# A change to a kernel

A Trainium2 kernel in raw Bass. Each change is traced through the code before it is run; then its result is given, and at the end why.

## The inputs

From the reference program:

~~~python
D_MODEL = 1024
BATCH = 1
SEQ = 256
DEPTH = 1
N_MIXERS = 3
N_LAYERS_A = len(range(0, DEPTH, N_MIXERS))
N_LAYERS_B = len(range(1, DEPTH, N_MIXERS))
N_LAYERS_C = len(range(2, DEPTH, N_MIXERS))
DEEPNORM_ALPHA = (2.0 * DEPTH) ** 0.25
DEEPNORM_BETA = (8.0 * DEPTH) ** -0.25
LN_EPS = 1e-5
A_HEADS = 8
A_HEAD_DIM = D_MODEL // A_HEADS
MOBA_BLOCK = 256
MOBA_TOPK = 3
MOBA_Q_CHUNK = 16
REL_BUCKETS = 32
REL_MAX_DIST = 128
B_GROUPS = 8
B_WIDTH = 2 * D_MODEL
B_CHUNK = 128
C_HEADS = 4
C_KEY_DIM = D_MODEL // 2
C_VAL_DIM = D_MODEL
C_DK = C_KEY_DIM // C_HEADS
C_DV = C_VAL_DIM // C_HEADS
C_GATE_RANK = 16
C_GATE_NORMALIZER = 16.0
C_CHUNK = 64
C_IN_WIDTH = 2 * C_KEY_DIM + 2 * C_VAL_DIM + C_GATE_RANK
N_EXPERTS = 32
TOP_K = 4
D_EXPERT = D_MODEL
SWIGLU_LIMIT = 7.0
SWIGLU_ALPHA = 1.702
MOE_ROW_BLOCK = 128
DEPTH_2 = 2
N_HEADS = 16
HEAD_DIM = D_MODEL // N_HEADS
D_FF = ((8 * D_MODEL // 3 + 127) // 128) * 128
CONV_WIDTH = 3
Q_BLOCK = 128
N_MIXERS_2 = 2
def setup_inputs(seed=0):
    out = dict(first_inputs(seed))
    for name, value in second_inputs(seed + 1).items():
        if name != "x":
            out[name + "_2"] = value
    return out
def setup_inputs(seed=0):
    import zlib
    import numpy as np
    out = dict(_drawn_inputs(seed))
    spreads = {}
    factors = {'moe_b_router': 2.914,
     'moe_b_gate_up': 8.0,
     'moe_b_down': 8.0,
     'g_mix_post_2': 2.725,
     'g_ffn_post_2': 2.899,
     'b_conv_2': 7.984}
    for name, (base, spread) in spreads.items():
        noise = np.random.default_rng([zlib.crc32(name.encode()), seed]).standard_normal(out[name].shape)
        drawn = base * np.exp(spread * noise) if base else spread * noise
        out[name] = __import__('jax').numpy.asarray(drawn.astype(out[name].dtype))
    for name, factor in factors.items():
        out[name] = (out[name] * factor).astype(out[name].dtype)
    return out
~~~

## The kernel

This version passes the check below. Parts that the changes do not touch are left out, as marked.

~~~python
from contextlib import ExitStack
import numpy as np
import concourse.bass as bass
from concourse import mybir
F32 = mybir.dt.float32
BF16 = mybir.dt.bfloat16
I32 = mybir.dt.int32
ALU = mybir.AluOpType
ACT = mybir.ActivationFunctionType
AX_X = mybir.AxisListType.X
P = 128
T = 256
TT = T // P
D = 1024
KD = D // P
HALF = 512
NG = D // P
HD2 = 64
E = 32
TOPK = 4
CAP = 64
MAX_EXTRA = 16
NIT = E + MAX_EXTRA + 1
F = 2816
FT = F // P
BUCKETS = 32
MAX_DIST = 128
ALPHA = 2.0 ** 0.25
LN_EPS = 1e-5
RMS_EPS = 1e-6
LIMIT = 7.0
SWIGLU_ALPHA = 1.702
NEG = -1e30
MODW = 6 * D
MB = 384
NMB = MODW // MB
R_WO, R_ACC, R_STREAM, R_GTG1, R_BMOD = 0, 8192, 14336, 20480, 22528
SLOT = 2048
GU_SLOTS, DN_SLOTS = 8, 4
SLOTS = GU_SLOTS + DN_SLOTS
def bucket_starts():
    exact = BUCKETS // 2
    n = np.arange(T)
    large = exact + (np.log(np.maximum(n, 1).astype(np.float32) / exact)
                     / np.float32(np.log(MAX_DIST / exact)) * (BUCKETS - exact)).astype(np.int32)
    b = np.where(n < exact, n, np.minimum(large, BUCKETS - 1))
    return [int(np.argmax(b == k)) for k in range(BUCKETS)] + [T]
def block_kernel(nc, a, out):
    with ExitStack() as ctx:
        def sb(name, shape, dt=F32):
            return ctx.enter_context(nc.sbuf_tensor(name, shape, dt))
        def sem(name):
            return ctx.enter_context(nc.semaphore(name))
        ds = bass.ds
        R = sb("big", [P, SLOTS * SLOT])
        G = sb("group_weights", [P, 2, 3 * D])
        XA = sb("x_rows", [P, TT, D])
        YB = sb("y_rows", [P, TT, D])
        XT = sb("x_cols", [P, KD, T])
        OT = sb("att_cols", [P, KD, T])
        SC = sb("scratch", [P, 8192])
        LNC = sb("ln_consts", [P, 2, D])
        GTG0 = sb("gate_gain0", [P, 2, D])
        ident = sb("ident", [P, P])
        ones = sb("ones", [P, P])
        ltri = sb("ltri", [P, P])
        ustr = sb("ustrict", [P, P])
        uinc = sb("uinc", [P, P])
# ... lines 69 to 73 left out
        cc = sb("cond_cols", [P, KD])
# ... lines 75 to 81 left out
        PS = ctx.enter_context(nc.psum_tensor("ps", [P, 8, HALF], F32))
# ... lines 83 to 89 left out
        def part(at, n):
            return SC[:, at:at + n]
        qab = part(0, 512).rearrange("p (h t) -> p h t", h=2)
        kab = part(512, 512).rearrange("p (h t) -> p h t", h=2)
        vT = part(1024, 256)
        V = part(1280, 512).rearrange("p (b s d) -> p b s d", b=2, s=2)
        Ssb = part(1792, 768)
        Pr = part(2560, 768)
        PT = part(3328, 768)
# ... lines 99 to 122 left out
        IE = part(7940, NIT)
# ... lines 124 to 145 left out
        vrow = YB
        bias_src = XT[0:8, 0, 0:32]
        bias_row = OT[0:8, 0:2, :].rearrange("p k t -> p (k t)")[:, 0:384]
        lf = part(3328, 32).rearrange("p (t h) -> p t h", t=2)
# ... lines 150 to 152 left out
        ncumR = LNC[0:16, 1, 0:256]
        bias_d = nc.dram_tensor("bias_scratch", [8, P, 384], F32).ap()
        cum_d = nc.dram_tensor("cum_scratch", [16, T], F32).ap()
# ... lines 156 to 162 left out
        bias_loaded = sem("bias_loaded")
        vec_turned = sem("vec_turned")
        vec_ready = sem("vec_ready")
        cond_ready = sem("cond_ready")
        silu_ready = sem("silu_ready")
        lnc_loaded = sem("lnc_loaded")
        xt_turned = sem("xt_turned")
        xt_act = sem("xt_act")
        xt_dve = sem("xt_dve")
        xn_ready = sem("xn_ready")
        ssq_ready = sem("ssq_ready")
        var_ready = sem("var_ready")
        rstd_ready = sem("rstd_ready")
        att_w = [sem(f"att_w{s}") for s in range(2)]
        qkv_done = sem("qkv_done")
        qv_evac = sem("qv_evac")
        k_evac = sem("k_evac")
        v_turned = sem("v_turned")
        v_evac = sem("v_evac")
        sc_done = sem("sc_done")
        max_ready = sem("max_ready")
        exp_ready = sem("exp_ready")
        prob_ready = sem("prob_ready")
        pt_turned = sem("pt_turned")
        pt_evac = sem("pt_evac")
# ... lines 188 to 191 left out
        r_done = sem("r_done")
        at_ready = sem("at_ready")
        mod_w = [sem(f"mod_w{s}") for s in range(2)]
        mod_summed = sem("mod_summed")
# ... lines 196 to 243 left out
        ncum_ready = sem("ncum_ready")
        ncum_written = sem("ncum_written")
        ncum_loaded = sem("ncum_loaded")
        out_stored = sem("out_stored")
        def bank(b, n=HALF, rows=slice(0, P), at=0):
            return PS[rows, b, at:at + n]
        def banks(b, n):
            return PS[:, :, :].rearrange("p b n -> p (b n)")[:, b * HALF:b * HALF + n]
# ... lines 252 to 255 left out
        def bcast(ap):
            return ap.partition_broadcast(P)
        blk = ctx.enter_context(nc.Block())
        @blk.sync
        def _(sp):
            def att_weights(p, g, half, s):
                src = rows_of(w_qkv[p]).rearrange("p k (c n) -> p k c n", c=3)
                for c in range(3):
                    sp.dma_start(G[:, s, c * D:(c + 1) * D].rearrange("p (k n) -> p k n", k=KD),
                                 src[:, :, c, ds(g * P, P)]).then_inc(att_w[s], 16)
            def mod_block(p, m, s):
                sp.dma_start(mstream[s], rows_of(a["w_mod_2"][p])[:, :, ds(m * MB, MB)]).then_inc(mod_w[s], 16)
            def attention_loads(p):
# ... lines 269 to 278 left out
                with sp.Fori(1, NG // 2) as i:
                    for s in range(2):
                        sp.wait_ge(qkv_done, i * 2 + (NG * p + s - 1))
                        att_weights(p, i * 2 + s, i, s)
                        if p < 2:
# ... lines 284 to 300 left out
            def ffn_weights(L, j, s):
                for c, name in enumerate(("w_ffn_gate_2", "w_ffn_up_2")):
                    sp.dma_start(G[:, s, c * D:(c + 1) * D].rearrange("p (k n) -> p k n", k=KD),
                                 rows_of(a[name][L])[:, :, ds(j * P, P)]).then_inc(ffn_w[s], 16)
            def ffn_down(L, j, s):
                sp.dma_start(G[:, s, 2 * D:3 * D], a["w_ffn_down_2"][L][ds(j * P, P), :]).then_inc(ffn_dw[s], 16)
            def ffn_loads(L):
                for s in range(2):
                    sp.wait_ge(qkv_done, NG * (L + 1) + NG - 1 + s)
                    ffn_weights(L, s, s)
                    ffn_down(L, s, s)
                with sp.Fori(1, FT // 2) as i:
                    for s in range(2):
                        sp.wait_ge(fgu_done, i * 2 + (FT * L + s - 1))
                        ffn_weights(L, i * 2 + s, s)
                        sp.wait_ge(fdn_done, i * 2 + (FT * L + s - 1))
                        ffn_down(L, i * 2 + s, s)
            def expert_slot(e, s):
                if s < GU_SLOTS:
                    src = a["moe_w_gate_up"][0, ds(e, 1)].rearrange("a (k p) n -> p (a k) n", p=P)[:, s, :]
                    sp.dma_start(slot[s], src).then_inc(ew[s], 16)
                else:
                    d = s - GU_SLOTS
                    src = a["moe_w_down"][0, ds(e, 1)].rearrange("a (k p) n -> p (a k) n", p=P)[:, 2 * d:2 * d + 2, :]
                    sp.dma_start(slot[s].rearrange("p (k n) -> p k n", k=2), src).then_inc(ew[s], 16)
            sp.dma_start(XA[:, :, :], x_rows).then_inc(x_loaded, 16)
            attention_loads(0)
            sp.wait_ge(qkv_done, NG)
            sp.dma_start(w_rt, rows_of(a["moe_w_router"][0])).then_inc(rt_w, 16)
            sp.wait_ge(mod_summed, NMB)
# ... lines 331 to 361 left out
        def _(pool):
            def triangle(t, inside, outside, pattern, mult, op):
                pool.memset(t[:, :], inside)
                pool.drain()
                pool.affine_select(out=t[:, :], in_=t[:, :], compare_op=op, fill=outside, base=0,
                                   pattern=[[pattern, P]], channel_multiplier=mult)
# ... lines 368 to 379 left out
            pool.memset(tmp2, 0.0).then_inc(consts_ready, 1)
            def to_rstd(t, source, scale, eps):
                pool.tensor_scalar(tmp2[:, t:t + 1], source, scale, eps, ALU.mult, ALU.add)
                pool.drain()
                pool.tensor_tensor(rstd[:, t:t + 1], tmp2[:, t:t + 1], mhalf[:, t:t + 1], ALU.pow)\
                    .then_inc(rstd_ready, 1)
# ... lines 386 to 398 left out
        def _(pe):
            mm = pe.matmul
            def turn_rows(k):
                src = XA if k < 2 else YB
                for t in range(TT):
                    if k == 0:
                        pe.wait_ge(x_loaded, 16)
                    else:
                        pe.wait_ge(xn_ready, TT * (k - 1) + t + 1)
                    for c in range(KD):
                        last = pe.transpose(PS[:, 4 + c // 2, (c % 2) * T + t * P:(c % 2) * T + (t + 1) * P],
                                            src[:, t, c * P:(c + 1) * P], ident[:, :])
                        if t == TT - 1 and c % 2:
                            last.then_inc(xt_turned, 1)
            def qkv(p, g, half, s, before_v):
                pe.wait_ge(att_w[s], half * 48 + (48 * (NG // 2) * p + 48))
                if not (p == 0 and isinstance(g, int) and g == 0):
                    pe.wait_ge(v_evac, g + NG * p)
                w = G[:, s, :].rearrange("p (c k n) -> p c k n", c=3, k=KD)
                for c, (b, at) in enumerate(((0, 0), (1, 0), (0, T))):
                    dst = bank(b, T, at=at)
                    if c == 2:
                        before_v()
                    for k in range(KD):
                        last = mm(dst, w[:, c, k, :], XT[:, k, :], start=(k == 0), stop=(k == KD - 1))
                last.then_inc(qkv_done, 1)
            def turn_vectors():
                pe.wait_ge(vrow_loaded, 16 * 11)
                for L in range(2):
                    pe.transpose(bank(2, 64, at=L * 256), vrow[0:64, L, 0:P], ident[0:64, 0:64])
                    pe.transpose(bank(2, 88, at=L * 256 + 64), vrow[0:88, L, P:2 * P], ident[0:88, 0:88])
                pe.wait_ge(silu_ready, 1)
                pe.transpose(bank(3, 8), vrow[0:8, 0, 2 * P:3 * P], ident[0:8, 0:8]).then_inc(vec_turned, 1)
                pe.wait_ge(cond_ready, 1)
            def turn_v(p, g, s):
                pe.wait_ge(qv_evac, g + (NG * p + 1))
                pe.wait_ge(k_evac, g + (NG * p + 1))
                for t in range(TT):
                    last = pe.transpose(PS[:, 1, T + t * P:T + (t + 1) * P], vT[:, t * P:(t + 1) * P], ident[:, :])
                last.then_inc(v_turned, 1)
            def scores(p, g):
                if p == 0:
                    mm(bank(2, T), qab[:, 0, P:T], kab[:, 0, :], start=True, stop=True)
                    last = mm(bank(2, P, at=T), qab[:, 0, 0:P], kab[:, 0, 0:P], start=True, stop=True)
                elif p == 1:
                    mm(bank(2), kab[:, 0, 0:P], qab[:, :, :], start=True, stop=False, skip_group_check=True)
                    mm(PS[:, 2, :].rearrange("p (h t) -> p h t", h=2)[:, :, 0:P], identb[:, :],
                       mask0[:, :].unsqueeze(1).to_broadcast([P, 2, P]), start=False, stop=True, skip_group_check=True)
                    mm(bank(3, T), kab[:, 0, P:T], qab[:, :, P:T], start=True, stop=False, skip_group_check=True)
                    last = mm(bank(3, T).rearrange("p (h t) -> p h t", h=2), identb[:, :],
                              mask0[:, :].unsqueeze(1).to_broadcast([P, 2, P]), start=False, stop=True,
                              skip_group_check=True)
                else:
                    mm(bank(2), qab[:, 0, P:T], kab[:, :, :], start=True, stop=False, skip_group_check=True)
                    mm(PS[:, 2, :].rearrange("p (h t) -> p h t", h=2)[:, :, P:T], identb[:, :],
                       mask1[:, :].unsqueeze(1).to_broadcast([P, 2, P]), start=False, stop=True, skip_group_check=True)
                    mm(bank(3, T), qab[:, 0, 0:P], kab[:, :, 0:P], start=True, stop=False, skip_group_check=True)
                    last = mm(bank(3, T).rearrange("p (h t) -> p h t", h=2), identb[:, :],
                              mask1[:, :].unsqueeze(1).to_broadcast([P, 2, P]), start=False, stop=True,
                              skip_group_check=True)
                last.then_inc(sc_done, 1)
            def turn_probs(p, g):
                pe.wait_ge(prob_ready, g + (NG * (p // 2) + 1))
                if p == 0:
                    pe.transpose(bank(4, P, at=0), Pr[:, T:T + P], ident[:, :])
                    pe.transpose(bank(4, P, at=P), Pr[:, 0:P], ident[:, :])
                    last = pe.transpose(bank(4, P, at=T), Pr[:, P:T], ident[:, :])
                else:
                    for h in range(2):
                        pe.transpose(bank(4, P, at=h * T), Pr[:, 512 + h * P:512 + (h + 1) * P], ident[:, :])
                        pe.transpose(bank(4, P, at=h * T + P), Pr[:, h * T:h * T + P], ident[:, :])
                        last = pe.transpose(bank(5, P, at=h * P), Pr[:, h * T + P:(h + 1) * T], ident[:, :])
                last.then_inc(pt_turned, 1)
            def decay_sums(g):
                pe.wait_ge(sp_ready, g + 1)
                mm(bank(2), ltri[:, :], Pr[:, 0:512], start=False, stop=False, skip_group_check=True)
                mm(PS[:, 2, :].rearrange("p (h t) -> p h t", h=2)[:, :, P:T], ones[:, :],
                   Pr[:, 512:768].rearrange("p (h t) -> p h t", h=2), start=False, stop=True, skip_group_check=True)
                mm(bank(3, T), ltri[:, :], Pr[:, 512:768], start=False, stop=True,
                   skip_group_check=True).then_inc(r_done, 1)
            def values(p, g, s):
                if p == 1:
                    pe.wait_ge(at_ready, g + 1)
                else:
                    pe.wait_ge(pt_evac, g + (NG * (p // 2) + 1))
                pe.wait_ge(v_evac, g + (NG * p + 1))
                if not (p == 0 and isinstance(g, int) and g == 0):
                    pe.wait_ge(o_evac, g + NG * p)
                if p == 0:
                    mm(bank(6, T), V[:, s, 0, :], PT[:, 0:T], start=True, stop=False, skip_group_check=True)
                    last = mm(bank(6, P, at=P), V[:, s, 1, :], PT[:, T:T + P], start=False, stop=True,
                              skip_group_check=True)
                else:
                    for h in range(2):
                        r = slice(HD2 * h, HD2 * (h + 1))
                        mm(bank(6, T, r), V[:, s, 0, r], PT[:, h * T:(h + 1) * T], start=True, stop=False,
                           skip_group_check=True)
                        last = mm(bank(6, P, r, at=P), V[:, s, 1, r], PT[:, 512 + h * P:512 + (h + 1) * P],
                                  start=False, stop=True, skip_group_check=True)
                last.then_inc(pv_done, 1)
            def step(p, g, half, s, first):
                def before_v():
                    if not first:
                        if p == 1:
                            decay_sums(g - 1)
                        else:
                            turn_probs(p, g - 1)
                qkv(p, g, half, s, before_v)
                if p == 0 and first:
                    turn_vectors()
                turn_v(p, g, s)
                if p == 1 and not first:
                    values(p, g - 1, 1 - s)
                scores(p, g)
                if p != 1 and not first:
                    values(p, g - 1, 1 - s)
            def attention(p):
                step(p, 0, 0, 0, True)
                step(p, 1, 0, 1, False)
                with pe.Fori(1, NG // 2) as i:
                    for s in range(2):
                        step(p, i * 2 + s, i, s, False)
                if p == 1:
                    decay_sums(NG - 1)
                else:
                    turn_probs(p, NG - 1)
                values(p, NG - 1, 1)
                pe.wait_ge(o_evac, NG * (p + 1))
            def modulation_gates(p):
                pe.wait_ge(mod_summed, NMB * (p + 1))
                for n, c in enumerate((4, 5, 10, 11)):
                    last = mm(bank(4 + n), ones[:, :], macc[:, c * HALF:(c + 1) * HALF], start=True, stop=True)
                last.then_inc(modfin_rows, 1)
            def modulation_columns(p, r):
                if r == 0:
                    pe.wait_ge(modfin_gates, p + 1)
                else:
                    pe.wait_ge(modfin_read, TT * p + 1)
                for n in range(16):
                    last = pe.transpose(bank(4 + n // 4, P, at=(n % 4) * P),
                                        macc[:, (24 * r + n) * P:(24 * r + n + 1) * P], ident[:, :])
                last.then_inc(modfin_turned, 1)
# ... lines 541 to 558 left out
            def wait_columns(k):
                pe.wait_ge(xt_act, k + 1)
                pe.wait_ge(xt_dve, k + 1)
            def feed_forward(L):
                def gate_up(j, jh, s):
                    pe.wait_ge(ffn_w[s], jh * 32 + (32 * (FT // 2) * L + 32))
                    if not (L == 0 and isinstance(j, int) and j < 2):
                        pe.wait_ge(fact_ready, j + (FT * L - 1))
                    w = G[:, s, 0:2 * D].rearrange("p (c k n) -> p c k n", c=2, k=KD)
                    for c in range(2):
                        for k in range(KD):
                            last = mm(bank(4 + s, T, at=c * T), w[:, c, k, :], XT[:, k, :],
                                      start=(k == 0), stop=(k == KD - 1))
                    last.then_inc(fgu_done, 1)
                def down(j, jh, s, first=False, end=False):
                    pe.wait_ge(ffn_dw[s], jh * 16 + (16 * (FT // 2) * L + 16))
                    pe.wait_ge(fact_ready, j + (FT * L + 1))
                    for t in range(TT):
                        for n in range(2):
                            last = mm(bank(2 * t + n), aT[s][:, t * P:(t + 1) * P],
                                      G[:, s, 2 * D + n * HALF:2 * D + (n + 1) * HALF],
                                      start=first, stop=end, skip_group_check=True)
                        if end and t == 0:
                            last.then_inc(fy_done, 1)
                    last.then_inc(fdn_done, 1)
# ... lines 584 to 592 left out
            def routing():
# ... lines 594 to 626 left out
                last.then_inc(rt_pe, 1)
            def gather(j, first=False):
                pe.wait_ge(selx_ready, j + 1)
                if not first:
                    pe.wait_ge(selT_ev, j)
                for t in range(TT):
                    for n in range(2):
                        last = mm(bank(6, HALF, slice(CAP * n, CAP * (n + 1))), selx[:, t, :],
                                  XA[:, t, n * HALF:(n + 1) * HALF], start=(t == 0), stop=(t == 1))
                last.then_inc(gat_mm, 1)
            def turn_gathered(j):
                pe.wait_ge(xe_ev, j + 1)
                for c in range(4):
                    last = pe.transpose(bank(7, P, at=c * P), xe[:, c * P:(c + 1) * P], ident[:, :])
                last.then_inc(xe_turned, 1)
            def scatter(i):
                pe.wait_ge(y_ev, i + 1)
                pe.wait_ge(selT_ev, i + 1)
                for q, b in enumerate((4, 5, 0, 1)):
                    t, n = q // 2, q % 2
                    mm(bank(b), selT[:, t * P:(t + 1) * P], ysb[:, n * HALF:(n + 1) * HALF],
                       start=True, stop=True).then_inc(sc_mm, 1)
# ... lines 649 to 688 left out
            def forget_gates():
                for t in range(TT):
                    for k in range(KD):
                        last = mm(bank(4, 16, at=t * 16), XT[:, k, t * P:(t + 1) * P], wfg[:, k, :],
                                  start=(k == 0), stop=(k == KD - 1))
                last.then_inc(flog_done, 1)
                pe.wait_ge(flog_dve, 2)
                mm(bank(5, 16), uinc[:, :], lf[:, 0, :], start=True, stop=True)
                mm(bank(5, 16, at=16), ones[:, :], lf[:, 0, :], start=True, stop=False)
                mm(bank(5, 16, at=16), uinc[:, :], lf[:, 1, :], start=False, stop=True)
                mm(bank(7, P, slice(0, 16)), lf[:, 0, :], uinc[:, :], start=True, stop=True)
                mm(bank(7, P, slice(0, 16), at=P), lf[:, 0, :], ones[:, :], start=True, stop=False)
                mm(bank(7, P, slice(0, 16), at=P), lf[:, 1, :], uinc[:, :], start=False,
                   stop=True).then_inc(cum_done, 1)
            pe.wait_ge(consts_ready, 1)
            turn_rows(0)
            wait_columns(0)
            attention(0)
            project_out(0)
            turn_rows(1)
            wait_columns(1)
            routing()
# ... lines 711 to 722 left out
        def _(act):
# ... lines 724 to 726 left out
            for L in range(2):
# ... lines 728 to 732 left out
                act.dma_start(vrow[66:88, L, P:2 * P], a["b_conv_2"][L].rearrange("(r n) -> r n", n=P))\
                   .then_inc(vrow_loaded, 16)
            act.dma_start(vrow[0:8, 0, 2 * P:3 * P], a["c_2"][0].rearrange("(r n) -> r n", n=P))\
               .then_inc(vrow_loaded, 16)
            act.dma_start(wfg[:, :, :], rows_of(a["w_fg_2"][0])).then_inc(small_loaded, 16)
            act.wait_ge(bias_row_ready, 1)
            act.dma_start(bias_d, bias_row.unsqueeze(1).to_broadcast([8, P, 384])).then_inc(bias_written, 16)
            def columns(k, scale=None, shift=None):
                for c in (0, 1, 4, 5):
                    act.wait_ge(xt_turned, 4 * k + c // 2 + 1)
                    src = PS[:, 4 + c // 2, (c % 2) * T:(c % 2 + 1) * T]
                    if scale is None:
                        last = fn(XT[:, c, :], src, ACT.Copy)
                    else:
                        last = fn(XT[:, c, :], src, ACT.Identity, bias=shift[:, c:c + 1], scale=scale[:, c:c + 1])
                last.then_inc(xt_act, 1)
            def evacuate(p, g):
                act.wait_ge(qkv_done, g + (NG * p + 1))
                if p == 1:
                    for h in range(2):
                        r = slice(HD2 * h, HD2 * (h + 1))
                        fn(qab[r, h, :], PS[r, 0, 0:T], ACT.Copy, scale=HD2 ** -0.5)
                else:
                    fn(qab[:, 0, :], PS[:, 0, 0:T], ACT.Copy, scale=(P if p == 0 else HD2) ** -0.5)
                fn(vT, PS[:, 0, T:2 * T], ACT.Copy).then_inc(qv_evac, 1)
                if p < 2:
                    fn(kab[:, 0, :], PS[:, 1, 0:T], ACT.Copy, scale=1.0 - 2.0 * p).then_inc(k_evac, 1)
            def value_rows(p, g, s):
                act.wait_ge(v_turned, g + (NG * p + 1))
                fn(V[:, s, :, :], PS[:, 1, T:2 * T].rearrange("p (t d) -> p t d", t=2), ACT.Copy).then_inc(v_evac, 1)
            def heads_out(p, g):
                act.wait_ge(pv_done, g + (NG * p + 1))
                fn(OT[:, ds(g, 1), :].squeeze(1), bank(6, T), ACT.Copy).then_inc(o_evac, 1)
            def softplus_tail(g):
                act.wait_ge(sc_done, g + (NG + 1))
                fn(Ssb, banks(2, 768), ACT.Abs)
                act.drain()
                fn(Ssb, Ssb, ACT.Exp, scale=-1.0)
                act.drain()
                fn(Ssb, Ssb, ACT.Ln, bias=1.0).then_inc(lnp_ready, 1)
            def weights_from_sums(g):
                act.wait_ge(r_done, g + 1)
                fn(PT, banks(2, 768), ACT.Exp, scale=-1.0).then_inc(at_ready, 1)
            def softmax_exp(p, g):
                act.wait_ge(max_ready, g + (NG * (p // 2) + 1))
                segs = ((0, T), (T, P)) if p == 0 else ((0, T), (T, T), (512, P), (640, P))
                for n, (lo, w) in enumerate(segs):
                    last = fn(Pr[:, lo:lo + w], Ssb[:, lo:lo + w], ACT.Exp, bias=nmx[:, n:n + 1],
                              accum_out=psum_l[:, n:n + 1])
                last.then_inc(exp_ready, 1)
            def turned_probs(p, g):
                act.wait_ge(pt_turned, g + (NG * (p // 2) + 1))
                w = 384 if p == 0 else 768
                fn(PT[:, 0:w], banks(4, w), ACT.Copy).then_inc(pt_evac, 1)
            def step(p, g, s, first):
                if not first:
                    if p == 1:
                        weights_from_sums(g - 1)
                    else:
                        turned_probs(p, g - 1)
                evacuate(p, g)
                if p < 2:
                    value_rows(p, g, s)
                if p == 1:
                    if not first:
                        heads_out(p, g - 1)
                    softplus_tail(g)
                else:
                    softmax_exp(p, g)
                    if p == 0 and not first:
                        heads_out(p, g - 1)
            def attention(p):
                step(p, 0, 0, True)
                step(p, 1, 1, False)
                with act.Fori(1, NG // 2) as i:
                    for s in range(2):
                        step(p, i * 2 + s, s, False)
                if p == 1:
                    weights_from_sums(NG - 1)
                else:
                    turned_probs(p, NG - 1)
                if p < 2:
                    heads_out(p, NG - 1)
            def squares(src, *ready):
                for t in range(TT):
                    act.wait_ge(*ready[t])
                    fn(junk[t], src(t), ACT.Square, accum_out=ssq[:, t:t + 1]).then_inc(ssq_ready, 1)
            def product(t):
                return banks(2 * t, D)
            def x_row(t):
                return XA[:, t, :]
            columns(0)
            act.wait_ge(vrow_loaded, 16 * 11)
            fn(vrow[0:8, 0, 2 * P:3 * P], vrow[0:8, 0, 2 * P:3 * P], ACT.Silu).then_inc(silu_ready, 1)
            act.wait_ge(bias_written, 16)
            act.dma_start(bias_tiles, bass.AP(tensor=bias_d.tensor, offset=P - 1, ap=[[383, P], [P * 384, 8], [1, T]]))\
# ... lines 829 to 841 left out
            def gathered(j):
                act.wait_ge(gat_mm, j + 1)
                fn(xe, bank(6), ACT.Copy).then_inc(xe_ev, 1)
            act.wait_ge(zero_ready, 1)
            fn(psum_l[:, 0:1], ident[:, 0:1], ACT.Copy).then_inc(y_ev, 1)
            fn(psum_l[:, 1:2], ident[:, 0:1], ACT.Copy).then_inc(selT_ev, 1)
            gathered(0)
            with act.Fori(0, n_items) as i:
                act.wait_ge(ew_used, i * SLOTS + GU_SLOTS)
                fn(hsb, banks(0, D), ACT.Copy).then_inc(h_ev, 1)
                gathered(i + 1)
                act.wait_ge(g_ready, i + 1)
                fn(ss_b, gs_b, ACT.Sigmoid, scale=SWIGLU_ALPHA).then_inc(sg_ready, 1)
                act.wait_ge(selT_turned, i + 1)
                fn(selT, bank(6, T), ACT.Copy).then_inc(selT_ev, 1)
                act.wait_ge(ew_used, i * SLOTS + SLOTS)
                fn(ysb, banks(4, D), ACT.Copy).then_inc(y_ev, 1)
            for L in range(2):
                squares(x_row, (x_updated, 4 * L + 1), (x_updated, 4 * L + 2))
                columns(2 + 2 * L, gsc[:, L, 0:8], shc[:, L, 0:8])
                if L == 1:
# ... lines 863 to 867 left out
                    act.drain()
                    fn(lfb, lfb, ACT.Ln, bias=1.0).then_inc(flog_act, 1)
                    act.wait_ge(ncum_ready, 1)
                    act.dma_start(cum_d, ncumR).then_inc(ncum_written, 16)
                    act.wait_ge(ncum_written, 16)
                    act.dma_start(ncum_b, bcast(cum_d)).then_inc(ncum_loaded, 16)
# ... lines 874 to 877 left out
                with act.Fori(0, FT // 2) as i:
                    for s in range(2):
                        act.wait_ge(cv_ready, i * 2 + (FT * L + s + 1))
                        fn(sl[s], cv[s], ACT.Silu).then_inc(sl_ready, 1)
                squares(product, (fy_done, L + 1), (fdn_done, FT * (L + 1)))
        @blk.vector
        def _(dve):
            tt, ts, stt = dve.tensor_tensor, dve.tensor_scalar, dve.scalar_tensor_tensor
            def columns(k, scale=None, shift=None):
                for c in (2, 3, 6, 7):
                    dve.wait_ge(xt_turned, 4 * k + c // 2 + 1)
                    src = PS[:, 4 + c // 2, (c % 2) * T:(c % 2 + 1) * T]
                    if scale is None:
                        last = dve.tensor_copy(XT[:, c, :], src)
                    else:
                        last = ts(XT[:, c, :], src, scale[:, c:c + 1], shift[:, c:c + 1], ALU.mult, ALU.add)
                last.then_inc(xt_dve, 1)
            def evacuate(p, g):
                dve.wait_ge(qkv_done, g + (NG * p + 1))
                for h in range(2):
                    r = slice(HD2 * h, HD2 * (h + 1))
                    last = dve.tensor_copy(kab[r, h, :], PS[r, 1, 0:T])
                last.then_inc(k_evac, 1)
            def value_rows(p, g, s):
                dve.wait_ge(v_turned, g + (NG * p + 1))
                dve.tensor_copy(V[:, s, :, :], PS[:, 1, T:2 * T].rearrange("p (t d) -> p t d", t=2))\
                   .then_inc(v_evac, 1)
            def softplus_sum(g):
                dve.wait_ge(lnp_ready, g + 1)
                stt(Pr, banks(2, 768), 0.0, Ssb, ALU.min, ALU.subtract, reverse1=True).then_inc(sp_ready, 1)
            def softmax(p, g):
                dve.wait_ge(sc_done, g + (NG * p + 1))
                if p == 0:
                    tt(Ssb[:, 0:T], bank(2, T), bias_tiles[:, ds(g, 1), :].squeeze(1), ALU.add)
                    tt(Ssb[:, T:384], bank(2, P, at=T), bias_tiles[:, ds(g, 1), P:T].squeeze(1), ALU.add)
# ... lines 913 to 915 left out
                    n = 2
                else:
                    for t, at, w, wk in ((1, 0, T, T), (0, 512, P, P)):
                        for h in range(2):
# ... lines 920 to 935 left out
            def heads_out(p, g):
                dve.wait_ge(pv_done, g + (NG * p + 1))
                dve.tensor_copy(OT[:, ds(g, 1), :].squeeze(1), bank(6, T)).then_inc(o_evac, 1)
            def modulation(p, g, r):
                dve.drain()
                dve.wait_ge(mod_w[r], g * 16 + (16 * (NMB // 2) * p + 16))
                w, acc = mstream[r], bank(5 + 2 * r, MB)
                ts(acc, w[:, 0, :], cc[:, 0:1], None, ALU.mult)
                dve.drain()
                for k in range(1, KD - 1):
                    stt(acc, w[:, k, :], cc[:, k:k + 1], acc, ALU.mult, ALU.add)
                    dve.drain()
                stt(macc[:, ds(g * (2 * MB) + r * MB, MB)], w[:, KD - 1, :], cc[:, KD - 1:KD], acc,
                    ALU.mult, ALU.add).then_inc(mod_summed, 1)
            def step(p, g, s, first):
                if p == 2:
                    evacuate(p, g)
                    value_rows(p, g, s)
                if p == 1:
                    modulation(p, g, 0)
                    softplus_sum(g)
                else:
                    softmax(p, g)
                if p == 2 and not first:
                    heads_out(p, g - 1)
                if p == 0:
                    modulation(p, g, 0)
                if p < 2:
                    modulation(p, g, 1)
            def attention(p):
                step(p, 0, 0, True)
                step(p, 1, 1, False)
                with dve.Fori(1, NG // 2) as i:
                    for s in range(2):
                        step(p, i * 2 + s, s, False)
                if p == 2:
                    heads_out(p, NG - 1)
            def modulation_gates(p):
                dve.wait_ge(modvec_loaded, 48 * (p + 1))
                dve.wait_ge(modfin_rows, p + 1)
                for k in range(2):
                    tt(banks(4 + 2 * k, D), banks(4 + 2 * k, D), bmod_rows[:, k, :], ALU.add)
                dve.drain()
                for k in range(2):
                    last = tt(gtg[p][:, k, :], banks(4 + 2 * k, D), gtg[p][:, k, :], ALU.mult)
                last.then_inc(modfin_gates, 1)
            def modulation_columns(p, r):
                dve.wait_ge(modfin_turned, TT * p + r + 1)
                for b in range(4):
                    last = dve.tensor_reduce(modc[:, 4 * b:4 * b + 4], bank(4 + b).rearrange("p (c q) -> p c q", c=4),
                                             AX_X, ALU.add)
                last.then_inc(modfin_read, 1)
                dve.drain()
                tt(shc[:, p, 8 * r:8 * r + 8], modc[:, 0:8], vcol[:, p, 24 * r:24 * r + 8], ALU.add)
                tt(modc[:, 8:16], modc[:, 8:16], vcol[:, p, 24 * r + 8:24 * r + 16], ALU.add)
                dve.drain()
                stt(gsc[:, p, 8 * r:8 * r + 8], modc[:, 8:16], 1.0, vcol[:, p, 48 + 8 * r:56 + 8 * r],
                    ALU.add, ALU.mult)
            def layer_norm_stats(t, source):
                y = banks(2 * t, D)
                stt(y, XA[:, t, :], ALPHA, source, ALU.mult, ALU.add)
                dve.drain()
                for h in range(2):
                    dve.bn_stats(bst[:, t, h, :], y[:, h * HALF:(h + 1) * HALF])
                dve.drain()
                dve.bn_aggr(mv[:, t, :], bst[:, t, :, :]).then_inc(var_ready, 1)
            def layer_norm_apply(k, t):
                y = banks(2 * t, D)
                dve.wait_ge(lnc_loaded, 32 * (k + 1))
                dve.drain()
                stt(y, y, mv[:, t, 0:1], LNC[:, 0, :], ALU.subtract, ALU.mult)
                dve.drain()
                dve.wait_ge(rstd_ready, TT * k + t + 1)
                return stt(XA[:, t, :], y, rstd[:, t:t + 1], LNC[:, 1, :], ALU.mult, ALU.add)
            def normed_rows(n, t):
                dve.wait_ge(rstd_ready, TT * n + t + 1)
                ts(YB[:, t, :], XA[:, t, :], rstd[:, t:t + 1], None, ALU.mult).then_inc(xn_ready, 1)
            def add_normed(n, t, g):
                y = banks(2 * t, D)
                dve.wait_ge(rstd_ready, TT * n + t + 1)
                stt(y, y, rstd[:, t:t + 1], g, ALU.mult, ALU.mult)
                dve.drain()
                tt(XA[:, t, :], XA[:, t, :], y, ALU.add).then_inc(x_updated, 1)
# ... lines 1019 to 1023 left out
                dve.tensor_copy(bias_row[:, T - hi:T - lo], bias_src[:, b:b + 1].to_broadcast([8, hi - lo]))
            dve.memset(bias_row[:, T:384], NEG)
            dve.drain()
            dve.memset(st[0:8, 47:48], 0.0).then_inc(bias_row_ready, 1)
            dve.wait_ge(bias_row_ready, 1)
            columns(0)
            dve.wait_ge(vec_turned, 1)
            for L in range(2):
                dve.tensor_copy(vcol[:, L, :], bank(2, 152, at=L * 256))
            dve.tensor_copy(cc[:, :], bank(3, KD)).then_inc(cond_ready, 1)
            dve.wait_ge(bias_loaded, 16)
            attention(0)
            for t in range(TT):
                dve.wait_ge(y_done, t + 1)
                layer_norm_stats(t, banks(2 * t, D))
                if t == 1:
                    modulation_columns(0, 1)
                layer_norm_apply(0, t).then_inc(xn_ready, 1)
                if t == 0:
# ... lines 1043 to 1124 left out
            def choose(j):
                for t in range(TT):
                    last = ts(selx[:, t, :], iota64[:, :], posx[:, t, ds(j, 1)], None, ALU.is_equal)
                last.then_inc(selx_ready, 1)
            def gathered_columns(j):
                dve.wait_ge(xe_turned, j + 1)
                dve.tensor_copy(xeT.rearrange("p (h c) s -> p c h s", h=2),
                                bank(7).rearrange("p (c h s) -> p c h s", c=4, h=2)).then_inc(xeT_ready, 1)
            def accumulate(i):
                for q, b in enumerate((4, 5, 0, 1)):
                    t, n = q // 2, q % 2
                    dve.wait_ge(sc_mm, i * 4 + (q + 1))
                    y = YB[:, t, n * HALF:(n + 1) * HALF]
                    tt(y, y, bank(b), ALU.add).then_inc(acc_done, 1)
# ... lines 1139 to 1146 left out
            with dve.Fori(0, n_items) as i:
# ... lines 1148 to 1160 left out
                dve.drain()
                ts(gs_b, gs_b, LIMIT, None, ALU.min).then_inc(g_ready, 1)
                ts(us_b, us_b, LIMIT, -LIMIT, ALU.min, ALU.max)
                dve.drain()
# ... lines 1165 to 1175 left out
            for L in range(2):
                for t in range(TT):
                    normed_rows(2 + 4 * L, t)
                if L == 0:
                    dve.memset(qab, 0.0)
                else:
                    dve.memset(kab, 0.0)
                columns(2 + 2 * L, gsc[:, L, 0:8], shc[:, L, 0:8])
                if L == 1:
                    dve.wait_ge(small_loaded, 48)
                    dve.wait_ge(flog_done, 1)
                    tt(lf, bank(4, 32).rearrange("p (t h) -> p t h", t=2),
                       bfg.unsqueeze(1).to_broadcast([P, 2, 16]), ALU.add)
                    dve.drain()
                    dve.memset(tmp_inc, 0.0).then_inc(flog_dve, 1)
                    dve.wait_ge(flog_act, 1)
                    stt(lf, lf, 0.0, lfb, ALU.min, ALU.subtract).then_inc(flog_dve, 1)
                    dve.wait_ge(cum_done, 1)
                    dve.tensor_copy(cumT, bank(5, 32).rearrange("p (t h) -> p t h", t=2))
                    ts(ncumR, bank(7, T, slice(0, 16)), -1.0, None, ALU.mult).then_inc(ncum_ready, 1)
                    dve.wait_ge(ncum_loaded, 16)
                attention(1 + L)
                if L == 0:
                    modulation_gates(1)
                for t in range(TT):
                    if L == 0:
                        modulation_columns(1, t)
                    if t == 1:
                        normed_rows(4 + 4 * L, 0)
# ... lines 1205 to 1228 left out
_INS = ["x", "rel_bias", "a_w_in", "a_w_out", "ln_g", "ln_b", "moe_w_router", "moe_b_router", "moe_w_gate_up",
# ... lines 1230 to 1232 left out
def kernel(**inputs):
# ... lines 1234 to 1237 left out
    for name in _INS:
        x = np.ascontiguousarray(inputs[name])
        arrays[f"in_{name}"] = x
        args[name] = nc.dram_tensor(f"in_{name}", x.shape, mybir.dt.from_np(x.dtype), kind="ExternalInput").ap()
    out = nc.dram_tensor("out_0", (1, T, D), F32, kind="ExternalOutput").ap()
# ... lines 1243 to 1246 left out
~~~

## The check

Each version is built for the chip and then run in the instruction-level simulator with its race detector on. The run must end, and the outputs must be finite and agree with the reference within bounds. A version can fail by a data race, a semaphore race, a deadlock, NaN or inf, wrong values, a read of memory that it has not written, or a refusal by the build. The simulator fills memory that was never written with NaN and refuses most reads of bytes that still belong to an earlier tile. The race detector takes semaphore waits and drains, with what follows from them, as order. Queue order serves between TensorE's matmuls and transposes, except in the row-tile case below; on another engine it does not order a compute instruction's write after an earlier compute instruction's read, whatever the distance. It also counts as data races, when nothing orders them, two engines on one PSUM bank and 32-partition quadrant, reads included; two matmuls from different row tiles of one tiling mode into one bank and quadrant; and two Pool instructions in which different Q7 cores both read or both write the same 16 partitions, the cores being counted from each operand's start partition. A wait on an engine's compute instruction covers its earlier compute instructions. Most reads of SBUF or PSUM bytes last written under another tensor's name are refused, padding included.

## Change 1, to the kernel above

~~~diff
--- before.py
+++ after.py
@@ -38,6 +38,7 @@
 SLOT = 2048
 GU_SLOTS, DN_SLOTS = 8, 4
 SLOTS = GU_SLOTS + DN_SLOTS
+V_BANK = (3, 4, 7)
 def bucket_starts():
     exact = BUCKETS // 2
     n = np.arange(T)
@@ -174,8 +175,10 @@
         var_ready = sem("var_ready")
         rstd_ready = sem("rstd_ready")
         att_w = [sem(f"att_w{s}") for s in range(2)]
+        qk_done = sem("qk_done")
         qkv_done = sem("qkv_done")
-        qv_evac = sem("qv_evac")
+        q_evac = sem("q_evac")
+        vT_ready = sem("vT_ready")
         k_evac = sem("k_evac")
         v_turned = sem("v_turned")
         v_evac = sem("v_evac")
@@ -412,15 +415,15 @@
                             last.then_inc(xt_turned, 1)
             def qkv(p, g, half, s, before_v):
                 pe.wait_ge(att_w[s], half * 48 + (48 * (NG // 2) * p + 48))
-                if not (p == 0 and isinstance(g, int) and g == 0):
-                    pe.wait_ge(v_evac, g + NG * p)
                 w = G[:, s, :].rearrange("p (c k n) -> p c k n", c=3, k=KD)
-                for c, (b, at) in enumerate(((0, 0), (1, 0), (0, T))):
-                    dst = bank(b, T, at=at)
+                for c, b in enumerate((0, 1, V_BANK[p])):
                     if c == 2:
+                        last.then_inc(qk_done, 1)
                         before_v()
+                        if not (p == 0 and isinstance(g, int) and g == 0):
+                            pe.wait_ge(v_evac, g + NG * p)
                     for k in range(KD):
-                        last = mm(dst, w[:, c, k, :], XT[:, k, :], start=(k == 0), stop=(k == KD - 1))
+                        last = mm(bank(b, T), w[:, c, k, :], XT[:, k, :], start=(k == 0), stop=(k == KD - 1))
                 last.then_inc(qkv_done, 1)
             def turn_vectors():
                 pe.wait_ge(vrow_loaded, 16 * 11)
@@ -428,15 +431,18 @@
                     pe.transpose(bank(2, 64, at=L * 256), vrow[0:64, L, 0:P], ident[0:64, 0:64])
                     pe.transpose(bank(2, 88, at=L * 256 + 64), vrow[0:88, L, P:2 * P], ident[0:88, 0:88])
                 pe.wait_ge(silu_ready, 1)
-                pe.transpose(bank(3, 8), vrow[0:8, 0, 2 * P:3 * P], ident[0:8, 0:8]).then_inc(vec_turned, 1)
+                pe.transpose(bank(6, 8), vrow[0:8, 0, 2 * P:3 * P], ident[0:8, 0:8]).then_inc(vec_turned, 1)
                 pe.wait_ge(cond_ready, 1)
             def turn_v(p, g, s):
-                pe.wait_ge(qv_evac, g + (NG * p + 1))
+                pe.wait_ge(vT_ready, g + (NG * p + 1))
+                for t in range(TT):
+                    last = pe.transpose(bank(V_BANK[p], P, at=T + t * P), vT[:, t * P:(t + 1) * P], ident[:, :])
+                last.then_inc(v_turned, 1)
+            def scores(p, g, first):
+                pe.wait_ge(q_evac, g + (NG * p + 1))
                 pe.wait_ge(k_evac, g + (NG * p + 1))
-                for t in range(TT):
-                    last = pe.transpose(PS[:, 1, T + t * P:T + (t + 1) * P], vT[:, t * P:(t + 1) * P], ident[:, :])
-                last.then_inc(v_turned, 1)
-            def scores(p, g):
+                if p == 1 and not first:
+                    pe.wait_ge(at_ready, g)
                 if p == 0:
                     mm(bank(2, T), qab[:, 0, P:T], kab[:, 0, :], start=True, stop=True)
                     last = mm(bank(2, P, at=T), qab[:, 0, 0:P], kab[:, 0, 0:P], start=True, stop=True)
@@ -506,11 +512,9 @@
                 qkv(p, g, half, s, before_v)
                 if p == 0 and first:
                     turn_vectors()
+                scores(p, g, first)
                 turn_v(p, g, s)
-                if p == 1 and not first:
-                    values(p, g - 1, 1 - s)
-                scores(p, g)
-                if p != 1 and not first:
+                if not first:
                     values(p, g - 1, 1 - s)
             def attention(p):
                 step(p, 0, 0, 0, True)
@@ -747,19 +751,22 @@
                         last = fn(XT[:, c, :], src, ACT.Identity, bias=shift[:, c:c + 1], scale=scale[:, c:c + 1])
                 last.then_inc(xt_act, 1)
             def evacuate(p, g):
-                act.wait_ge(qkv_done, g + (NG * p + 1))
+                act.wait_ge(qk_done, g + (NG * p + 1))
                 if p == 1:
                     for h in range(2):
                         r = slice(HD2 * h, HD2 * (h + 1))
-                        fn(qab[r, h, :], PS[r, 0, 0:T], ACT.Copy, scale=HD2 ** -0.5)
+                        last = fn(qab[r, h, :], PS[r, 0, 0:T], ACT.Copy, scale=HD2 ** -0.5)
                 else:
-                    fn(qab[:, 0, :], PS[:, 0, 0:T], ACT.Copy, scale=(P if p == 0 else HD2) ** -0.5)
-                fn(vT, PS[:, 0, T:2 * T], ACT.Copy).then_inc(qv_evac, 1)
+                    last = fn(qab[:, 0, :], PS[:, 0, 0:T], ACT.Copy, scale=(P if p == 0 else HD2) ** -0.5)
+                last.then_inc(q_evac, 1)
                 if p < 2:
                     fn(kab[:, 0, :], PS[:, 1, 0:T], ACT.Copy, scale=1.0 - 2.0 * p).then_inc(k_evac, 1)
+            def value_columns(p, g):
+                act.wait_ge(qkv_done, g + (NG * p + 1))
+                fn(vT, bank(V_BANK[p], T), ACT.Copy).then_inc(vT_ready, 1)
             def value_rows(p, g, s):
                 act.wait_ge(v_turned, g + (NG * p + 1))
-                fn(V[:, s, :, :], PS[:, 1, T:2 * T].rearrange("p (t d) -> p t d", t=2), ACT.Copy).then_inc(v_evac, 1)
+                fn(V[:, s, :, :], bank(V_BANK[p], T, at=T).rearrange("p (t d) -> p t d", t=2), ACT.Copy).then_inc(v_evac, 1)
             def heads_out(p, g):
                 act.wait_ge(pv_done, g + (NG * p + 1))
                 fn(OT[:, ds(g, 1), :].squeeze(1), bank(6, T), ACT.Copy).then_inc(o_evac, 1)
@@ -785,12 +792,13 @@
                 w = 384 if p == 0 else 768
                 fn(PT[:, 0:w], banks(4, w), ACT.Copy).then_inc(pt_evac, 1)
             def step(p, g, s, first):
+                evacuate(p, g)
                 if not first:
                     if p == 1:
                         weights_from_sums(g - 1)
                     else:
                         turned_probs(p, g - 1)
-                evacuate(p, g)
+                value_columns(p, g)
                 if p < 2:
                     value_rows(p, g, s)
                 if p == 1:
@@ -893,14 +901,14 @@
                         last = ts(XT[:, c, :], src, scale[:, c:c + 1], shift[:, c:c + 1], ALU.mult, ALU.add)
                 last.then_inc(xt_dve, 1)
             def evacuate(p, g):
-                dve.wait_ge(qkv_done, g + (NG * p + 1))
+                dve.wait_ge(qk_done, g + (NG * p + 1))
                 for h in range(2):
                     r = slice(HD2 * h, HD2 * (h + 1))
                     last = dve.tensor_copy(kab[r, h, :], PS[r, 1, 0:T])
                 last.then_inc(k_evac, 1)
             def value_rows(p, g, s):
                 dve.wait_ge(v_turned, g + (NG * p + 1))
-                dve.tensor_copy(V[:, s, :, :], PS[:, 1, T:2 * T].rearrange("p (t d) -> p t d", t=2))\
+                dve.tensor_copy(V[:, s, :, :], bank(V_BANK[p], T, at=T).rearrange("p (t d) -> p t d", t=2))\
                    .then_inc(v_evac, 1)
             def softplus_sum(g):
                 dve.wait_ge(lnp_ready, g + 1)
@@ -1030,7 +1038,7 @@
             dve.wait_ge(vec_turned, 1)
             for L in range(2):
                 dve.tensor_copy(vcol[:, L, :], bank(2, 152, at=L * 256))
-            dve.tensor_copy(cc[:, :], bank(3, KD)).then_inc(cond_ready, 1)
+            dve.tensor_copy(cc[:, :], bank(6, KD)).then_inc(cond_ready, 1)
             dve.wait_ge(bias_loaded, 16)
             attention(0)
             for t in range(TT):
~~~

### Trace

1. Hunks in order.
- `V_BANK = (3, 4, 7)`: V bank per pass p.
- Semaphores: `qv_evac` goes; `qk_done`, `q_evac`, `vT_ready` arrive.
- `qkv`: V moves from bank 0 cols T.. to `V_BANK[p]` cols 0..T; `qk_done` goes on the last K matmul; the `v_evac` wait moves to just before V.
- `turn_vectors`: the cond transpose moves from bank 3 to bank 6.
- `turn_v`: writes `V_BANK[p]` cols T.., waits only `vT_ready`.
- `scores`: waits `q_evac`, `k_evac`, and for p=1 `at_ready >= g`.
- PE `step`: scores, turn_v, then values in every pass.
- ACT: `evacuate` on `qk_done`; new `value_columns`; `evacuate` precedes `weights_from_sums`/`turned_probs`.
- DVE: `evacuate` on `qk_done`; `value_rows` reads `V_BANK[p]`; `cc` is read from bank 6.

2. Banks 0 and 1 lost the early `v_evac` wait. Can Q of g overwrite bank 0 while it is being evacuated for g-1? `scores(g-1)` waits `q_evac` and `k_evac` at 8p+g, and PE issues the Q matmuls of g after it. In p=2 `k_evac` comes from DVE, in p=0,1 from ACT; both counts run one per head (0+1, 8+1, 16+1 at each pass start). No old reader remains.

3. qab and kab. ACT `evacuate(g)` waits `qk_done >= 8p+g+1`, whose matmul follows `scores(g-1)` on PE. The PSUM page of the Trainium skill says matmuls start and complete in program order, so that increment means the old reads have ended. DVE's kab write has the same wait. For p=1,2 the memset of qab or kab precedes `columns` on DVE, and PE's Q follows `wait_columns`.

4. vT, V and the V bank. `value_columns(g)` waits `qkv_done`, which follows `turn_v(g-1)` on PE, so vT is free. `turn_v(g)` waits `vT_ready`, so ACT has left the bank before the transposes write it. V of g waits `v_evac >= 8p+g`, so `value_rows(g-1)` has left it. Slot s of `V` was last read by `values(g-2)`, before `turn_v(g)`. The cases g=1, g=4 and g=7 close alike.

5. p=0, g=0. Bank 6 takes the cond transpose after `columns(0)`, which PE has waited for by `wait_columns(0)`. The operand and 8-column shape are unchanged, and DVE reads `bank(6, KD)` after `vec_turned`. PE then waits `cond_ready`, whose copy follows the bank 2 copies on DVE. Scores into bank 2 and later values into bank 6 are ordered. Bank 3 collides with nothing in p=0: probabilities use 4, modulation uses 5 and 7.

6. p=0 steady state, g=4: `turn_probs(3)` waits `prob_ready >= 4`, so softmax has read bank 2 before `scores(4)`. PT: `turned_probs(3)` waits `pt_turned >= 4`, issued after `values(2)`. ACT order is evacuate, turned_probs, value_columns, value_rows, softmax_exp; PE supplies qk_done, pt_turned, qkv_done, sc_done, v_turned in that order. Each wait has an earlier supplier.

7. p=1 moves scores ahead of values. Does `scores(g)` overwrite the sums ACT is still reading? `at_ready >= g` is met by `weights_from_sums(g-1)`, and `decay_sums(g-1)` is earlier on PE. g=1 needs 1, g=7 needs 7. ACT reaches that function after `evacuate(g)`, which needs only `qk_done`. It then waits `qkv_done`, `v_turned`, `pv_done`, `sc_done`; PE gives sc_done, v_turned, pv_done without needing a later ACT item first. There is no cycle. V in bank 4 is apart from modulation in 5 and 7, and scores in 2 and 3. Its earlier column readers are covered by `wait_columns(2)`.

8. p=2 in the loop. Scores take banks 2 and 3, probabilities 4 and 5, values 6, V 7; modulation is not called. DVE order evacuate, value_rows, softmax, heads_out fits PE's K, V, scores, turn_v, values. `values(g-1)` needs `o_evac >= 16+g-1`, made by DVE in step g-1. The steady state is ordered.

9. p=2, g=0: who last used bank 7? `forget_gates` writes `bank(7, P, slice(0, 16))` and its second half, ending in `cum_done`. DVE then does `ts(ncumR, bank(7, T, slice(0, 16)), -1.0, ...)` with `ncum_ready`. Does PE learn of that read before V of head 0?

10. Follow PE's waits in `qkv(2, 0, ...)`. `att_w[0]` counts weight loads. Q and K go to banks 0 and 1. `before_v` does nothing because `first` is True. Then `v_evac >= 16`, already reached at the end of p=1, eight in each of p=0 and p=1. The V matmuls into bank 7 follow. None of these comes from DVE's work after `cum_done`. `flog_dve >= 2` precedes the bank 7 matmuls inside `forget_gates`, so it cannot cover their reader.

11. Could another wait close it? `ncum_ready` is waited by ACT, and `ncum_loaded` by DVE. PE first hears from either through `q_evac` and `k_evac`, in `scores(2, 0)`, which now stands after V. Before the change V went to bank 0, and PE touched bank 7 only far later. The unordered pair is DVE reading bank 7, rows 0..15, and PE writing all rows of bank 7: same bank, quadrant 0, and overlapping columns. DVE also copies `cumT` ahead of the `ts`, while PE needs only 16 Q/K matmuls. PE's top-level lines after routing and `attention_loads` are left out; nothing printed shows a wait there on `ncum_ready`.

12. Pass ends. The last `values(p, 7)` waits `v_evac` at 8(p+1), so project_out in banks 0..3 and the gates in 4..7 find the V bank read. Operands stay legal: fp32 transposes into PSUM, ACT/DVE reading one PSUM source, each output within a bank.

13. Finding: p=0 and p=1 are ordered, and no cycle or wrong count appears. The one open pair is the V matmul of the third attention's first head against DVE's read of the cumulative sums in bank 7. It lacks an order on every schedule, so the race detector should report it ahead of any wrong value. The reservation is the omitted PE top level. Forecast: a data race on PSUM bank 7.

Verdict before the run: it fails with a data race (chance of passing: 9 in 100).

### Result

The version failed with a data race.

~~~text
PsumBankConflict: PSUM bank conflict (core 0): PE WRITE(ps) and the earlier DVE READ(ps) both use PSUM bank 7, partitions 0-31, and nothing orders them: the earlier instruction is DVE instruction #1152 and engine PE is only synchronized with DVE instructions through #1150.
Prior Instruction I-3540 : DVE TensorScalarPtr out=[dt.float32@ln_consts_set+1024:[[2048, 16], [1, 256]]] in=[dt.float32@ps_set+3584:[[4096, 16], [1, 256]], -1] op0=AluOpType.mult reverse0=False op1=AluOpType.bypass reverse1=False apply_transpose=False is_tensor_scalar_addr=False is_scalar_tensor_tensor=False is_tensor_tensor_scan=False negate_second_output=False  update:S[ncum_ready]++1
Current Instruction I-1722 :  PE Matmult wait:S[v_evac]>=16 out=[dt.float32@ps_set+3584:[[4096, 128], [1, 256]]] in=[dt.float32@x_cols_set:[[2048, 128], [1, 256]], dt.float32@group_weights_set+2048:[[6144, 128], [1, 128]]] start_tensor_calc=True stop_tensor_calc=False tile_size=(128, 128) tile_position=(0, 0) 
~~~

## Trying a fix

Steps 9 to 11 found it: DVE #1152 is the `ncumR` read of bank 7, PE's matmul at `v_evac>=16` is V of head 0, and PE knows DVE only through #1150. PE needs `ncum_ready` before that V; `before_v` supplies it after Q and K.

~~~diff
--- before.py
+++ after.py
@@ -505,4 +505,6 @@
             def step(p, g, half, s, first):
                 def before_v():
+                    if p == 2 and first:
+                        pe.wait_ge(ncum_ready, 1)
                     if not first:
                         if p == 1:
~~~

`ncum_ready` reaches 1 on the very `ts` that reads bank 7, so the wait orders that read and the earlier `cumT` copy before V. Its supplier needs only `cum_done`, which PE has likely issued before `attention(2)`, so no cycle should form. Banks 3 and 4 in the other passes have their readers covered. The risk is a second race in the third pass, or one resting on left-out lines, that the first stop hid. Chance of passing: 88 in 100.

The patched version passed the check.

The run confirms that the wait closes the bank 7 race and that no second fault follows in the simulator; the patched version was not run on a chip. The patch cures the fault: `ncum_ready` comes from the reading `ts` itself. Only V of the third pass's first head gives up overlap with that read; Q and K stay early. That `cum_done` is issued before `attention(2)` was a guess at left-out lines, marked as likely; the pass agrees with it.

## Why change 1 failed

The deciding rule, in the check's text and on the Trainium skill's PSUM page: two engines on one bank and quadrant need an order. In the passing kernel V used bank 0, and PE had no printed write to bank 7 there until long after `turn_v` had waited for `k_evac`, a DVE increment that follows the read. On a chip an overlap raises an error and spoils reads, and an early V overwrites the sums; not run.

The trace in hindsight. The forecast was right, and by the real cause. Steps 9 to 11 decided it: bank 7 as the last place of the sums, then PE's waits listed one by one up to V. The message confirms that the left-out PE lines hold no ordering wait, the reservation of steps 11 and 13. Step 12's "project_out in banks 0..3" rests on left-out lines. The pass of the patched version supports the orderings of steps 2 to 8 in the simulator, since the repair leaves those lines alone.

To carry over. When a matmul output moves to another PSUM bank, find the last access to that bank and quadrant by each other engine, and check that a wait PE makes before its first write there comes from that access, from a later compute instruction or drain of its engine, or from an instruction that other waits order after it; a count already met in earlier passes orders nothing new.
